# A change to a kernel

A Trainium2 kernel in Tile for eight cores. Each change is traced through the code before it is run; then its result is given, and at the end why.

## The reference

~~~python
import functools
import jax, jax.numpy as jnp
from jax import lax
import numpy as np
D_MODEL = 1024
BATCH = 1
SEQ = 256
DEPTH = 2
N_MIXERS = 2
N_SUB = 3
EPS = 1e-6
HG_KDIM = 128
HG_HEADS = D_MODEL // HG_KDIM
HG_VDIM = D_MODEL // HG_HEADS
HG_F = HG_HEADS * HG_KDIM
HG_CHUNK = 64
GM_FFN = 6 * D_MODEL
GM_HALF = GM_FFN // 2
GM_GROUPS = 8
GM_GDIM = GM_HALF // GM_GROUPS
GM_CHUNK = 128
D_FF = ((8 * D_MODEL // 3 + 127) // 128) * 128
N_HGRN = (DEPTH + 1) // 2
N_GMLP = DEPTH // 2
kernel_name = "hybrid_hgrn2_gmlp_macaron_adaln"
def rms_norm(h, g):
    hf = h.astype(jnp.float32)
    y = hf * lax.rsqrt(jnp.mean(hf * hf, axis=-1, keepdims=True) + EPS)
    return (y * g.astype(jnp.float32)).astype(h.dtype)
def layer_norm(h, g, b):
    hf = h.astype(jnp.float32)
    mu = jnp.mean(hf, axis=-1, keepdims=True)
    d = hf - mu
    y = d * lax.rsqrt(jnp.mean(d * d, axis=-1, keepdims=True) + EPS)
    return (y * g.astype(jnp.float32) + b.astype(jnp.float32)).astype(h.dtype)
def swiglu(h, w_in, w_out):
    a, b = jnp.split(h @ w_in, 2, axis=-1)
    return (jax.nn.silu(a) * b) @ w_out
def hgrn2_mix(h, w_in, w_out, out_norm, lb):
    B, S, _ = h.shape
    f32 = jnp.float32
    proj = h @ w_in
    q, f, i, g = jnp.split(proj, [HG_F, 2 * HG_F, 2 * HG_F + D_MODEL], axis=-1)
    q = jax.nn.silu(q.astype(f32))
    fx = f.astype(f32)
    log_f = jnp.logaddexp(jnp.log(lb), jnp.log1p(-lb) + jax.nn.log_sigmoid(fx))
    k = (1.0 - lb) * jax.nn.sigmoid(-fx)
    nc = S // HG_CHUNK
    def to_chunks(t, d):
        return t.reshape(B, nc, HG_CHUNK, HG_HEADS, d).transpose(1, 0, 3, 2, 4)
    qc = to_chunks(q, HG_KDIM)
    kc = to_chunks(k, HG_KDIM)
    vc = to_chunks(i.astype(f32), HG_VDIM)
    bc = jnp.cumsum(to_chunks(log_f, HG_KDIM), axis=3)
    causal = jnp.tril(jnp.ones((HG_CHUNK, HG_CHUNK), bool))[:, :, None]
    def step(state, inp):
        qb, kb, vb, bb = inp
        o_inter = jnp.einsum('bhtk,bhkv->bhtv', qb * jnp.exp(bb), state)
        diff = bb[:, :, :, None, :] - bb[:, :, None, :, :]
        decay = jnp.exp(jnp.where(causal, diff, -jnp.inf))
        scores = jnp.einsum('bhtk,bhtsk,bhsk->bhts', qb, decay, kb)
        o_intra = jnp.einsum('bhts,bhsv->bhtv', scores, vb)
        b_last = bb[:, :, -1:, :]
        k_dec = kb * jnp.exp(b_last - bb)
        new_state = state * jnp.exp(b_last[:, :, 0, :, None]) + jnp.einsum('bhsk,bhsv->bhkv', k_dec, vb)
        return new_state, o_inter + o_intra
    state0 = jnp.zeros((B, HG_HEADS, HG_KDIM, HG_VDIM), f32)
    _, o = lax.scan(step, state0, (qc, kc, vc, bc))
    o = o.transpose(1, 0, 3, 2, 4).reshape(B, S, HG_HEADS, HG_VDIM)
    gate = jax.nn.silu(g.astype(f32)).reshape(B, S, HG_HEADS, HG_VDIM)
    o = rms_norm(o, out_norm) * gate
    return o.reshape(B, S, D_MODEL).astype(h.dtype) @ w_out
def gmlp_mix(h, w_in, b_in, ln_g, ln_b, w_s, b_s, w_out):
    B, S, _ = h.shape
    z = jax.nn.gelu(h @ w_in + b_in)
    u, v = jnp.split(z, 2, axis=-1)
    v = layer_norm(v, ln_g, ln_b)
    nc = S // GM_CHUNK
    vc = v.reshape(B, nc, GM_CHUNK, GM_GROUPS, GM_GDIM)
    ws = w_s * jnp.tril(jnp.ones((GM_CHUNK, GM_CHUNK), w_s.dtype))[None]
    vm = jnp.einsum('gts,bnsgc->bntgc', ws, vc) + b_s.T[None, None, :, :, None]
    return (u * vm.reshape(B, S, GM_HALF)) @ w_out
def sublayer(x, fn, pre_g, post_g, shift, scale, gate, res_w):
    h = rms_norm(x, pre_g) * (1.0 + scale) + shift
    return x + res_w * gate * rms_norm(fn(h), post_g)
def setup_float32(seed: int = 0) -> dict:
    key = jax.random.key(0)
    ks = jax.random.split(key, 24)
    f32 = jnp.float32
    def nrm(k, shape, s):
        return s * jax.random.normal(k, shape, f32)
    return {
        "x": nrm(ks[0], (BATCH, SEQ, D_MODEL), 1.0),
        "c": nrm(ks[1], (BATCH, D_MODEL), 1.0),
        "ada_w": nrm(ks[2], (DEPTH, D_MODEL, 3 * N_SUB * D_MODEL), 0.5 * D_MODEL ** -0.5),
        "ada_b": nrm(ks[3], (DEPTH, 3 * N_SUB * D_MODEL), 0.02),
        "norm_pre": 1.0 + nrm(ks[4], (DEPTH, N_SUB, D_MODEL), 0.02),
        "norm_post": 1.0 + nrm(ks[5], (DEPTH, N_SUB, D_MODEL), 0.02),
        "ffn_w_in": nrm(ks[6], (DEPTH, 2, D_MODEL, 2 * D_FF), D_MODEL ** -0.5),
        "ffn_w_out": nrm(ks[7], (DEPTH, 2, D_FF, D_MODEL), D_FF ** -0.5),
        "hg_w_in": nrm(ks[8], (N_HGRN, D_MODEL, 2 * HG_F + 2 * D_MODEL), D_MODEL ** -0.5),
        "hg_w_out": nrm(ks[9], (N_HGRN, D_MODEL, D_MODEL), D_MODEL ** -0.5),
        "hg_out_norm": 1.0 + nrm(ks[10], (N_HGRN, HG_VDIM), 0.02),
        "hg_lb": nrm(ks[11], (DEPTH + 1, HG_F), 0.1),
        "gm_w_in": nrm(ks[12], (N_GMLP, D_MODEL, GM_FFN), D_MODEL ** -0.5),
        "gm_b_in": nrm(ks[13], (N_GMLP, GM_FFN), 0.02),
        "gm_ln_g": 1.0 + nrm(ks[14], (N_GMLP, GM_HALF), 0.02),
        "gm_ln_b": nrm(ks[15], (N_GMLP, GM_HALF), 0.02),
        "gm_w_s": nrm(ks[16], (N_GMLP, GM_GROUPS, GM_CHUNK, GM_CHUNK), GM_CHUNK ** -0.5),
        "gm_b_s": 1.0 + nrm(ks[17], (N_GMLP, GM_GROUPS, GM_CHUNK), 0.02),
        "gm_w_out": nrm(ks[18], (N_GMLP, GM_HALF, D_MODEL), GM_HALF ** -0.5),
    }
def reference_float32(x, c, ada_w, ada_b, norm_pre, norm_post, ffn_w_in, ffn_w_out,
              hg_w_in, hg_w_out, hg_out_norm, hg_lb,
              gm_w_in, gm_b_in, gm_ln_g, gm_ln_b, gm_w_s, gm_b_s, gm_w_out):
    B = x.shape[0]
    lb_all = jnp.cumsum(jax.nn.softmax(hg_lb.astype(jnp.float32), axis=0), axis=0)
    cond = jax.nn.silu(c)
    for i in range(DEPTH):
        mod = (cond @ ada_w[i] + ada_b[i]).reshape(B, 3 * N_SUB, D_MODEL)[:, :, None, :]
        j = i // N_MIXERS
        if i % N_MIXERS == 0:
            mixer = functools.partial(hgrn2_mix, w_in=hg_w_in[j], w_out=hg_w_out[j],
                                      out_norm=hg_out_norm[j], lb=lb_all[i])
        else:
            mixer = functools.partial(gmlp_mix, w_in=gm_w_in[j], b_in=gm_b_in[j], ln_g=gm_ln_g[j],
                                      ln_b=gm_ln_b[j], w_s=gm_w_s[j], b_s=gm_b_s[j], w_out=gm_w_out[j])
        fns = (functools.partial(swiglu, w_in=ffn_w_in[i, 0], w_out=ffn_w_out[i, 0]),
               mixer,
               functools.partial(swiglu, w_in=ffn_w_in[i, 1], w_out=ffn_w_out[i, 1]))
        res_ws = (0.5, 1.0, 0.5)
        for s in range(N_SUB):
            x = sublayer(x, fns[s], norm_pre[i, s], norm_post[i, s],
                         mod[:, 3 * s], mod[:, 3 * s + 1], mod[:, 3 * s + 2], res_ws[s])
    return x
_drawn_inputs = setup_float32
def setup_float32(seed=0):
    import zlib
    import numpy as np
    out = dict(_drawn_inputs(seed))
    spreads = {}
    factors = {'norm_pre': 4.254,
     'norm_post': 5.616,
     'hg_out_norm': 7.929,
     'hg_lb': 8.0,
     'gm_b_in': 8.0,
     'gm_ln_g': 8.0,
     'gm_ln_b': 8.0,
     'gm_b_s': 8.0}
    for name, (base, spread) in spreads.items():
        noise = np.random.default_rng([zlib.crc32(name.encode()), seed]).standard_normal(out[name].shape)
        drawn = base * np.exp(spread * noise) if base else spread * noise
        out[name] = __import__('jax').numpy.asarray(drawn.astype(out[name].dtype))
    for name, factor in factors.items():
        out[name] = (out[name] * factor).astype(out[name].dtype)
    return out
def setup_inputs():
    return {k: jnp.asarray(v).astype(jnp.bfloat16) for k, v in setup_float32(0).items()}
def reference(**inputs):
    out = reference_float32(**{k: v.astype(jnp.float32) for k, v in inputs.items()})
    return jax.tree.map(lambda v: v.astype(jnp.bfloat16), out)
~~~

## The kernel

This version passes the check below. Parts that the changes do not touch are left out, as marked.

~~~python
import ml_dtypes
import numpy as np
import concourse.bass as bass
from concourse import mybir
BF = mybir.dt.bfloat16
F32 = mybir.dt.float32
I32 = mybir.dt.int32
ACTF = mybir.ActivationFunctionType
OP = mybir.AluOpType
AX = mybir.AxisListType
ALL = ("core_a", "core_b", "hbm")
EPS = 1e-6
RSQRT_MAGIC = float(0x5F3759DF)
NCH = 8
FF = 352
KT = (128, 128, 96)
GC = 384
BIG = 2.0 ** 62
WINDOW = 3
FREE = 14
def input_shard_spec():
    return {
# ... lines 23 to 33 left out
def _tables():
# ... lines 35 to 37 left out
    G = np.zeros((n, 9, n), np.float32)
    M = np.zeros((n, 8, n), np.float32)
    for l in range(7):
        L = 2 << l
# ... lines 42 to 54 left out
def kernel(tc, ins, outs):
# ... lines 56 to 59 left out
    E = mybir.EngineType
    pe, act, dve, pool, sp = nc.tensor, nc.scalar, nc.vector, nc.gpsimd, nc.sync
# ... lines 62 to 67 left out
    ):
        a2a = [[xp.tile([128, 8, 128], BF, name=f"a2a{s}{h}") for h in range(2)] for s in range(6)]
        agb = [[xp.tile([128, 8, NCH, 16], BF, name=f"ag{s}{h}") for h in range(2)] for s in range(6)]
        modb = [xp.tile([128, 8, 24], F32, name=f"mod{i}") for i in range(6)]
        ag0 = [xp.tile([128, 8, NCH, 16], BF, name=f"agx{h}") for h in range(2)]
        lnst = [xp.tile([128, 8, 3], F32, name=f"lnst{h}") for h in range(2)]
# ... lines 74 to 78 left out
        ):
            sems = list(cc.sems)
            last = [None]
            def mm(*a, **k):
                last[0] = pe.matmul(*a, **k)
            def tr(*a, **k):
                last[0] = pe.transpose(*a, **k)
            def send(dst, src, **pat):
                sem = sems.pop()
                inc = cc.remote_dma_broadcast_einops(dst, src, remote_sem=sem, **pat)
                cc.wait_inc(sem, inc, acquire=[dst])
            flow = []
            queue = []
            def bulk(dst, src):
# ... lines 93 to 96 left out
                if len(flow) >= WINDOW and len(flow) > FREE:
                    tc.add_manual_dep(d.ins, flow[-WINDOW].ins.name, mybir.DependencyInfo(
                        mybir.DependencyClass.Sync, mybir.DependencyReason.DATA), reason="load window")
                if gate[0] is not None:
                    tc.add_manual_dep(d.ins, gate[0].ins.name, mybir.DependencyInfo(
# ... lines 102 to 106 left out
            def pump(n):
                for dst, src in queue[:n]:
                    d = sp.dma_start(out=dst, in_=src)
                    tc.add_manual_dep(d.ins, last[0].ins.name, mybir.DependencyInfo(
                        mybir.DependencyClass.Sync, mybir.DependencyReason.DATA), reason="load pace")
                del queue[:n]
            ada = {}
            def load_ada(i, eng=None):
                ada[i] = wp.tile([128, 3072], BF, name=f"ada{i}", tag="ada", bufs=3)
                src = ins["ada_w"][i // 3, :, (i % 3) * 3072:(i % 3 + 1) * 3072]
                if eng is not None:
                    eng.dma_start(out=ada[i][:], in_=src)
                else:
                    for k in range(4):
                        bulk(ada[i][:, k * 768:(k + 1) * 768], src[:, k * 768:(k + 1) * 768])
            load_ada(0, act)
            c_sb = cp.tile([128, 1], BF, name="c_sb")
            sp.dma_start(out=c_sb[:], in_=ins["c"][0].rearrange("(p o) -> p o", o=1))
            tab = cp.tile([128, 384 + 17 * 128], BF, name="tab")
            sp.dma_start(out=tab[:, 0:384], in_=tab_d[:, 0:384])
            xo = cp.tile([128, 2, 128], BF, name="xo")
            for h in range(2):
                sp.dma_start(out=xo[:, h, :], in_=x[0, bass.ds(pid * 16 + h * 128, 16), :].rearrange("t (c d) -> (t c) d", d=128))
            prm = cp.tile([96, 128], BF, name="prm")
            sp.dma_start(out=prm[0:48, :], in_=ins["norm_pre"].rearrange("l s (c d) -> (l s c) d", d=128))
            sp.dma_start(out=prm[48:96, :], in_=ins["norm_post"].rearrange("l s (c d) -> (l s c) d", d=128))
            adab = [cp.tile([72, 128], BF, name=f"adab{l}") for l in range(2)]
            sp.dma_start(out=adab[0][:], in_=ins["ada_b"][0].rearrange("(c d) -> c d", d=128))
            lbn = cp.tile([128, 3, 128], BF, name="lbn")
# ... lines 136 to 138 left out
            def load_ffn(i):
                l, j = i // 2, i % 2
                wi = wp.tile([128, NCH, 2, FF], BF, name=f"wi{i}", tag="wi", bufs=2)
# ... lines 142 to 151 left out
            def load_out(i):
                l, j = i // 2, i % 2
                wo = wp.tile([128, 3, 1024], BF, name=f"wo{i}", tag="wo", bufs=2)
                for k in range(3):
                    for q in range(2):
                        bulk(wo[0:KT[k], k, q * 512:(q + 1) * 512], ins["ffn_w_out"][l, j, k * 128:k * 128 + KT[k], q * 512:(q + 1) * 512])
                w_out[i] = wo
# ... lines 159 to 163 left out
            onesV = cp.tile([128, 128], BF, name="onesV")
            dve.memset(onesV[:], 1.0 / 128)
            ones1 = cp.tile([128, 128], BF, name="ones1")
            dve.memset(ones1[:], 1.0)
            epsc = cp.tile([128, 1], F32, name="epsc")
            dve.memset(epsc[:], EPS)
            nhalf = cp.tile([128, 1], F32, name="nhalf")
            dve.memset(nhalf[:], -0.5)
            def act_tables(name):
                act.preload_act_table_set(name)
            SILU, LN_EXP, GELU = "silu_and_others", "natural_log_exp_and_others", "gelu_apprx_tanh_and_others"
            identf = cp.tile([128, 128], F32, name="identf")
            statf = cp.tile([128, 128], F32, name="statf")
            act_tables(LN_EXP)
            ce = cp.tile([128, 1], F32, name="ce")
# ... lines 179 to 181 left out
            cond = cp.tile([128, 1], BF, name="cond")
# ... lines 183 to 185 left out
            def warm(dst, n):
                for _ in range(n):
                    mm(dst, ident, ident, start=True, stop=True)
            def idle(q, n):
                warm(pp.tile([128, 128], F32, name="ps_w", tag=f"y{q}")[:], n)
            def ada_mm(i):
                ps = pp.tile([128, 24], F32, name="ps_ada", tag="st")
                for j in range(24):
                    mm(ps[:, j:j + 1], ada[i][:, j * 128:(j + 1) * 128], cond[:], start=True, stop=True)
                sb = wk.tile([128, 24], F32, name="ada_sb")
                act.copy(sb[:], ps[:])
                send(modb[i][:], sb[:], repeat="R p f -> S p R f")
            def rows_to_cols(src, rows, name, tag="st"):
                ps = pp.tile([128, rows], BF, name="ps_rt", tag=tag)
                tr(ps[:], src, tab[0:rows, 0:rows])
                sb = cp.tile([128, rows], F32, name=name)
                dve.tensor_copy(sb[:], ps[:])
                return sb
            coefs = {}
            def mods_dve(i):
                eng = dve if i == 0 else pool
                red = wk.tile([128, 24], F32, name="mods_r")
                dve.tensor_reduce(red[:], modb[i][:].rearrange("p r j -> p j r"), AX.X, OP.add)
                m = cp.tile([128, 24], F32, name=f"mods{i}")
                eng.tensor_tensor(m[:], red[:], adabT[i // 3][:, (i % 3) * 24:(i % 3 + 1) * 24], OP.add)
                ac = wk.tile([128, 2, NCH], F32, name="ac")
                eng.tensor_scalar(m[:, 8:16], m[:, 8:16], 1.0, None, OP.add)
                eng.tensor_tensor(ac[:, 0, :], m[:, 8:16], prmT[:, i * 8:i * 8 + 8], OP.mult)
                eng.tensor_tensor(ac[:, 1, :], m[:, 16:24], prmT[:, 48 + i * 8:56 + i * 8], OP.mult)
                coefs[i] = [ac, m[:, 0:8]]
            def mods_bc(i):
                ac = coefs[i][0]
                acb = wk.tile([128, 2, 16, NCH], F32, name="acb", tag="acb", bufs=1)
                src = ac[:].unsqueeze(2).broadcast_to([128, 2, 16, NCH])
                if i == 1:
                    act.copy(acb[:], src)
                else:
                    pool.tensor_copy(acb[:], src)
                coefs[i].append(acb)
            def mods_pe(i):
                acb = coefs[i][2]
                ps = pp.tile([128, 2, 128], F32, name="ps_ac", tag="st")
                for j in range(2):
                    mm(ps[:, j, :], acb[:, j].rearrange("p t c -> p (t c)"), identf[:], start=True, stop=True)
                tb = wk.tile([128, 2, 128], F32, name="act")
                act.copy(tb[:], ps[:])
                coefs[i] = (tb[:, 0, :], coefs[i][1], tb[:, 1, :])
            def bc_ch(ap):
                return ap.unsqueeze(2).broadcast_to([128, NCH, 16])
            def row_sq(src, ss):
                jk = wk.tile([128, 128], BF, name="c_sq")
                act.activation(jk[:], src, ACTF.Square, accum_out=ss)
            def tok_mean(ss, n, name):
                ps = pp.tile([128, n], F32, name="ps_st", tag="st")
                mm(ps[:], statf[:], ss, start=True, stop=True)
                return ps
            def rsqrt(v, name):
                y = wk.tile([128, 1], F32, name=name)
                pool.tensor_tensor(y[:], v, nhalf[:], OP.pow)
                return y
            h_now = {}
            def publish(s, h, hb):
                buf = agb[s][h] if s >= 0 else ag0[h]
                send(buf[:], hb, repeat="R p c t -> S p R c t")
                h_now[h] = lambda ch: buf[:, :, ch, :]
            def contig(s, h, hc):
                dve.tensor_copy(hc[:].rearrange("p c (r t) -> p r c t", t=16), agb[s][h][:])
            adabT = [None, None]
            xres = [cp.tile([128, 128], F32, name=f"xres{h}") for h in range(2)]
            ss0 = [wk.tile([128, 1], F32, name="c_s0") for h in range(2)]
# ... lines 256 to 258 left out
            vsq = [[cp.tile([128, 1], F32, name=f"vsq{h}{q}") for q in range(2)] for h in range(2)]
            r0 = []
            for h in range(2):
                ps = pp.tile([128, 1], F32, name="ps_r0", tag=f"o{h}")
# ... lines 263 to 271 left out
            for h in range(2):
                xr.append(wk.tile([128, 128], BF, name="c_hs"))
                act.activation(xr[h][:], xo[:, h, :], ACTF.Copy, scale=r0[h][:])
                pt0.append(pp.tile([128, 128], F32, name="ps_pt", tag=f"y{h}"))
# ... lines 276 to 278 left out
            for h in range(2):
                pt = pt0[h][:].rearrange("p (t c) -> p c t", t=16)
                ha = wk.tile([128, NCH, 16], F32, name="c_xa")
                dve.tensor_tensor(ha[:], pt, bc_ch(coefs[0][0][:, 0, :]), OP.mult)
                hb = wk.tile([128, NCH, 16], BF, name="c_hb")
# ... lines 284 to 287 left out
            onm = cp.tile([128, 1], BF, name="onm")
            sp.dma_start(out=onm[:], in_=ins["hg_out_norm"][0].rearrange("(p o) -> p o", o=1))
            load_ada(1)
            hwi = wp.tile([128, NCH, 4, 128], BF, name="hwi")
# ... lines 292 to 297 left out
            hwo = wp.tile([128, 1024], BF, name="hwo")
            bulk(hwo[:], ins["hg_w_out"][0])
            gbu = cp.tile([3, 128], BF, name="gbu")
            sp.dma_start(out=gbu[:], in_=ins["gm_b_in"][0, bass.ds(pid * GC, GC)].rearrange("(a b) -> a b", b=128))
            gbv = cp.tile([1, GC], BF, name="gbv")
            sp.dma_start(out=gbv[:], in_=ins["gm_b_in"][:, bass.ds(pid * GC + 8 * GC, GC)])
            glg = cp.tile([128, GC], BF, name="glg")
            sp.dma_start(out=glg[:], in_=ins["gm_ln_g"].broadcast_to([128, GC]))
            glb = cp.tile([1, GC], BF, name="glb")
            sp.dma_start(out=glb[:], in_=ins["gm_ln_b"][:, :])
            gws = cp.tile([128, 128], BF, name="gws")
            sp.dma_start(out=gws[:], in_=ins["gm_w_s"][0, 0])
            gbs = cp.tile([1, 128], BF, name="gbs")
# ... lines 311 to 317 left out
            gwi = wp.tile([128, NCH, 2, GC], BF, name="gwi")
# ... lines 319 to 321 left out
            gwo = wp.tile([128, 3, 1024], BF, name="gwo")
# ... lines 323 to 327 left out
            lb_max = cp.tile([128, 128], F32, name="lb_mx")
            dve.tensor_tensor(lb_max[:], lbn[:, 0, :], lbn[:, 1, :], OP.max)
            dve.tensor_tensor(lb_max[:], lb_max[:], lbn[:, 2, :], OP.max)
            lb_e = cp.tile([128, 3, 128], F32, name="lb_e")
# ... lines 332 to 339 left out
            def emit_out(s, h, lhs, rhs, parts):
                po = [pp.tile([128, 4, 128], F32, name="ps_o", tag=f"o{b}") for b in range(2)]
                src = wk.tile([128, 8, 16, NCH], BF, name="a2a_src")
                n = len(parts)
                def unit(kt):
                    for b in range(2):
                        for d in range(4):
                            mm(po[b][:, d, :], lhs(kt, b * 4 + d), rhs(kt), start=(kt == 0 and d == 0), stop=(kt == n - 1 and d == 3), skip_group_check=True)
                        if kt < n - 1:
                            continue
                        o_v = po[b][:].rearrange("p c (s t) -> p s t c", t=16)
                        s_v = src[:, :, :, b * 4:b * 4 + 4]
                        if b == 0:
                            dve.tensor_copy(s_v, o_v)
                        else:
                            evac[0] = act.copy(s_v, o_v)
                    if kt == n - 1:
                        send(a2a[s][h][:], src[:].rearrange("p s t c -> p s (t c)"), rearrange="R p S f -> S p R f")
                return [lambda kt=kt: unit(kt) for kt in range(n)]
            def ffn_units(i, s, h):
                hv = h_now[h]
                hid = [wk.tile([128, 128], BF, name=f"hid{j}") for j in range(3)]
                pab = [None] * 3
                def w_unit(j, ab):
                    n = KT[j]
                    if ab == 0:
                        pab[j] = pp.tile([128, 2, 128], F32, name="ps_ab", tag=f"ab{j}")
                    p = pab[j]
                    if j == 0 and ab == 0:
                        warm(p[:, 0, :], 26 if s == 0 and h == 0 else 4)
                    for k in range(NCH):
                        mm(p[0:n, ab, :], w_in[i][:, k, ab, j * 128:j * 128 + n], hv(k), start=(k == 0), stop=(k == NCH - 1))
                def post(j):
                    n, p = KT[j], pab[j]
                    e = wk.tile([128, 128], F32, name="f_e")
                    act.activation(e[0:n, :], p[0:n, 0, :], ACTF.Silu)
                    dve.tensor_tensor(hid[j][0:n, :], e[0:n, :], p[0:n, 1, :], OP.mult)
                o = emit_out(s, h, lambda kt, ch: w_out[i][0:KT[kt], kt, ch * 128:(ch + 1) * 128],
                             lambda kt: hid[kt][0:KT[kt], :], KT)
                u = {f"{'ab'[ab]}{j}": (lambda j=j, ab=ab: w_unit(j, ab)) for j in range(3) for ab in range(2)}
                u.update({f"p{j}": (lambda j=j: post(j)) for j in range(3)})
                u.update({f"w{j}": o[j] for j in range(3)})
                return u
            def hg_setup_b():
                e = hg_keep["e"]
                sm = cp.tile([128, 128], F32, name="lb_s")
# ... lines 386 to 388 left out
                lb = cp.tile([128, 128], F32, name="lb_n")
                dve.tensor_tensor(lb[:], e[:, 0, :], sm[:], OP.mult)
                oml = cp.tile([128, 128], F32, name="oml_n")
                dve.tensor_scalar(oml[:], lb[:], -1.0, 1.0, OP.mult, OP.add)
                lbh = cp.tile([128, 128], BF, name="lb_h")
                dve.tensor_copy(lbh[:], oml[:])
                lbl = cp.tile([128, 128], BF, name="lb_l")
                dve.tensor_tensor(lbl[:], oml[:], lbh[:], OP.subtract)
                hg_keep["hl"] = (lb, lbh, lbl)
            def hg_setup_c():
                lb, lbh, lbl = hg_keep["hl"]
                ps = pp.tile([128, 128], F32, name="ps_lb", tag="st")
                mm(ps[:, 0:1], lbh[:], ident[:, 0:1], start=True, stop=False)
                mm(ps[:, 0:1], lbl[:], ident[:, 0:1], start=False, stop=True)
                omt = cp.tile([128, 1], F32, name="omt")
                dve.tensor_copy(omt[:], ps[:, 0:1])
                onf = cp.tile([128, 1], F32, name="onf")
                dve.tensor_copy(onf[:], onm[:])
                hg_keep["c"] = (lb, omt, onf)
                adabT[1] = rows_to_cols(adab[1][:], 72, "adabT1", "y1")
            def hg_units(s, h):
# ... lines 410 to 412 left out
                def u_hc():
                    t["hc"] = wk.tile([128, NCH, 128], BF, name="h_contig")
                    contig(s - 1, h, t["hc"])
                def u_nat():
                    pfi = pp.tile([128, 2, 128], F32, name="ps_fi", tag="ab0")
                    for k in range(NCH):
                        mm(pfi[:], t["hc"][:, k, :], hwi[:, k, 1:3, :], start=(k == 0), stop=(k == NCH - 1))
                    e = wk.tile([128, 128], F32, name="hg_e", tag="b6")
                    act.activation(e[:], pfi[:, 0, :], ACTF.Exp, scale=-1.0)
                    dve.tensor_scalar(e[:], e[:], BIG, None, OP.min)
                    r = wk.tile([128, 128], F32, name="hg_r", tag="b7")
                    dve.tensor_tensor(r[:], e[:], lb[:], OP.mult)
                    ln1 = wk.tile([128, 128], F32, name="hg_ln1", tag="f_e")
# ... lines 426 to 428 left out
                def u_nat2():
                    r, ln1, pfi = t["r"], t["ln1"], t["pfi"]
                    ln = wk.tile([128, 128], F32, name="hg_ln")
                    dve.tensor_tensor(ln[:], r[:], ln1[:], OP.subtract)
                    hi = wk.tile([128, 128], BF, name="hg_hi")
                    dve.tensor_copy(hi[:], ln[:])
                    lo = wk.tile([128, 128], BF, name="hg_lo")
                    dve.tensor_tensor(lo[:], ln[:], hi[:], OP.subtract)
                    t.update(hi=hi, lo=lo)
                def u_v():
                    v = cp.tile([128, 128], BF, name=f"hg_v{h}")
                    act.copy(v[:], t["pfi"][:, 1, :])
                    t["v"] = v
                def u_tr(j):
                    if j == 0:
                        t["pq"] = pp.tile([128, 3, 128], F32, name="ps_qfg", tag="ab1")
                        t["e3"] = wk.tile([128, 3, 128], F32, name="hg_e3", tag="b3")
                        warm(t["pq"][:, 0, :], 8 if h == 0 else 0)
                    pq = t["pq"]
                    col = (0, 1, 3)[j]
                    for k in range(NCH):
                        mm(pq[:, j, :], hwi[:, k, col, :], hv(k), start=(k == 0), stop=(k == NCH - 1))
                def u_ex():
                    pq, e = t["pq"], t["e3"]
                    act.activation(e[:, 0:3:2, :], pq[:, 0:3:2, :], ACTF.Exp, scale=-1.0)
                    act.activation(e[:, 1, :], pq[:, 1, :], ACTF.Exp)
                def u_r3(a, b):
                    e = t["e3"][:, a:b, :]
                    dve.tensor_scalar(e, e, BIG, None, OP.min)
                    if a == 0:
                        t["r3"] = wk.tile([128, 3, 128], F32, name="hg_r3", tag="b5")
                    r = t["r3"][:, a:b, :]
                    act.activation(r, e, ACTF.Ln, bias=1.0)
                    act.activation(r, r, ACTF.Exp, scale=-1.0)
                def u_arg():
                    pa = [pp.tile([128, 4, 128], F32, name="ps_arg", tag=f"o{b}") for b in range(2)]
                    for b in range(2):
                        for q, w in enumerate((t["hi"], t["lo"])):
                            if b == 0:
                                mm(pa[0][:], w[:], Gt[:, 0:512], start=(q == 0), stop=(q == 1))
                            else:
                                mm(pa[1][:, 0:3, :], w[:], Gt[:, 512:896], start=(q == 0), stop=False, skip_group_check=True)
                                mm(pa[1][:, 3, :], w[:], Gt[:, (7 + h) * 128:(8 + h) * 128], start=False, stop=(q == 1), skip_group_check=True)
                    t["pa"] = pa
                def u_E(b):
                    if b == 0:
                        t["E"] = wk.tile([128, 8, 128], BF, name="hg_E", tag="b0")
                    act.activation(t["E"][:, b * 4:b * 4 + 4, :], t["pa"][b][:], ACTF.Exp)
                def u_qkg():
                    r, pq = t["r3"], t["pq"]
                    kq = wk.tile([128, 2, 128], BF, name="hg_kq")
                    dve.tensor_scalar(kq[:, 0, :], r[:, 1, :], omt[:, 0:1], None, OP.mult)
                    dve.tensor_tensor(kq[:, 1, :], r[:, 0, :], pq[:, 0, :], OP.mult)
                    t.update(kq=kq, kT=kq[:, 0, :], qT=kq[:, 1, :])
                def u_g():
                    r, pq = t["r3"], t["pq"]
                    gT = wk.tile([128, 128], F32, name="hg_gT")
                    dve.scalar_tensor_tensor(gT[:], pq[:, 2, :], onf[:], r[:, 2, :], OP.mult, OP.mult)
                    t["gT"] = gT
                def u_x(b):
                    Ex = t["E"]
                    if b == 0:
                        t["x"] = wk.tile([128, 2, 8, 128], BF, name="hg_x", tag="b1")
                        t["kx"], t["qx"] = t["x"][:, 0], t["x"][:, 1]
                        if h == 0:
                            hg_keep["kx"], hg_keep["v"] = t["kx"], t["v"]
                    sl = slice(b * 4, b * 4 + 4)
                    dve.tensor_tensor(t["x"][:, :, sl, :], Ex[:, sl, :].unsqueeze(1).broadcast_to([128, 2, 4, 128]),
                                      t["kq"][:].unsqueeze(2).broadcast_to([128, 2, 4, 128]), OP.mult)
                def u_sc(b):
                    if b == 0:
                        t["P"] = wk.tile([128, 8, 128], BF, name="hg_P", tag="b2")
                    P, kx, qx = t["P"], t["kx"], t["qx"]
                    psc = pp.tile([128, 4, 128], F32, name="ps_sc", tag=f"o{b}")
                    for j in range(4):
                        l = b * 4 + j
                        if l < 7:
                            mm(psc[:, j, :], kx[:, l, :], qx[:, l, :], start=True, stop=True)
                        else:
                            mm(psc[:, j, :], t["kT"], t["qT"], start=True, stop=True)
                    dve.tensor_tensor(P[:, b * 4:b * 4 + 4, :], psc[:], Mt[:, b * 4:b * 4 + 4, :], OP.mult)
                    if b == 1 and h == 1:
                        pcx = pp.tile([128, 128], F32, name="ps_cx", tag="ab2")
                        mm(pcx[:], hg_keep["kx"][:, 7, :], qx[:, 7, :], start=True, stop=True)
                        Px = wk.tile([128, 128], BF, name="hg_Px")
                        act.copy(Px[:], pcx[:])
                        t["Px"] = Px
                def u_ho():
                    P = t["P"]
                    po = pp.tile([128, 128], F32, name="ps_ho", tag="ab2")
                    if h == 1:
                        mm(po[:], hg_keep["v"][:], t["Px"][:], start=True, stop=False)
                    for l in range(8):
                        mm(po[:], t["v"][:], P[:, l, :], start=(l == 0 and h == 0), stop=(l == 7))
                    osq = wk.tile([128, 128], BF, name="hg_osq")
                    act.activation(osq[:], po[:], ACTF.Square)
                    og = wk.tile([128, 128], F32, name="hg_og", tag="b7")
                    dve.tensor_tensor(og[:], t["gT"][:], po[:], OP.mult)
                    t.update(osq=osq, og=og)
                def u_hn():
                    osq, og = t["osq"], t["og"]
                    pst = pp.tile([128, 128], F32, name="ps_hst", tag="ab2")
                    mm(pst[:], onesV[:], osq[:], start=True, stop=True)
                    lr = wk.tile([128, 128], F32, name="hg_lr", tag="b6")
                    act.activation(lr[:], pst[:], ACTF.Ln, bias=epsc[:])
                    act.activation(lr[:], lr[:], ACTF.Exp, scale=-0.5)
                    oh = wk.tile([128, 128], BF, name="hg_oh")
                    dve.tensor_tensor(oh[:], og[:], lr[:], OP.mult)
                    t["oh"] = oh
                u = dict(hc=u_hc, nat=u_nat, nat2=u_nat2, v=u_v, ex=u_ex, r3=lambda: u_r3(0, 3), E0=lambda: u_E(0), E1=lambda: u_E(1), x0=lambda: u_x(0), x1=lambda: u_x(1), gt=u_g, q=lambda: u_tr(0), g=lambda: u_tr(2), f=lambda: u_tr(1), arg=u_arg, qkg=u_qkg,
                         sc0=lambda: u_sc(0), sc1=lambda: u_sc(1), ho=u_ho, hn=u_hn)
                (u["out"],) = emit_out(
                    s, h, lambda kt, ch: hwo[:, ch * 128:(ch + 1) * 128], lambda kt: t["oh"][:], (128,))
                return u
            gm = {}
            def gm_setup(i):
                if i == 0:
                    gm["bu"] = rows_to_cols(gbu[:], 3, "gm_bu", "y0")
                    ps = pp.tile([128, 128], BF, name="ps_wsT", tag="st")
                    tr(ps[:], gws[:], ident)
                    wsT = cp.tile([128, 128], BF, name="wsT")
                    dve.tensor_tensor(wsT[:], tri, ps[:], OP.mult)
                    gm["wsT"] = wsT
                    return
                ps2 = pp.tile([1, 128], F32, name="ps_wsum", tag="y1")
                mm(ps2[:], ones1[:, 0:1], gm["wsT"][:], start=True, stop=True)
                wsr = cp.tile([1, 128], F32, name="wsr")
                dve.tensor_copy(wsr[:], ps2[:])
                wsh = cp.tile([1, 128], BF, name="wsh")
                dve.tensor_copy(wsh[:], wsr[:])
                wsl = cp.tile([1, 128], BF, name="wsl")
                dve.tensor_tensor(wsl[:], wsr[:], wsh[:], OP.subtract)
                gm["rows"] = (wsh, wsl)
            def gm_units(s, h):
                t = {}
                hv = h_now[h]
                def u_hc():
                    t["hc"] = wk.tile([128, NCH, 128], BF, name="h_contig")
                    contig(s - 1, h, t["hc"])
                def u_v():
                    pv = pp.tile([128, GC], F32, name="ps_v", tag="ab0")
                    for k in range(NCH):
                        mm(pv[:], t["hc"][:, k, :], gwi[:, k, 1, :], start=(k == 0), stop=False)
                    mm(pv[:], ones1[0:1, :], gbv[:], start=False, stop=True)
                    t["pv"] = pv
                def u_vg():
                    pv = t["pv"]
                    vg = wk.tile([128, GC], BF, name="gm_vg", tag="b0")
                    act.activation(vg[:], pv[:], ACTF.Gelu_apprx_tanh)
                    st = wk.tile([128, 6], F32, name="gm_bn")
                    dve.bn_stats(st[:], vg[:])
                    mv = wk.tile([128, 2], F32, name="gm_mv")
                    dve.bn_aggr(mv[:], st[:])
                    tp = wk.tile([128, 3], F32, name="gm_tp")
# ... lines 583 to 587 left out
                def u_u(j):
                    if j == 0:
                        t["pu"] = pp.tile([128, 3, 128], F32, name="ps_u", tag="ab1")
                        t["uT"] = wk.tile([128, 3, 128], BF, name="gm_uT", tag="b3")
                        if h == 0:
                            warm(t["pu"][:, 0, :], 8)
                    pu, uT = t["pu"], t["uT"]
                    for k in range(NCH):
                        mm(pu[:, j, :], gwi[:, k, 0, j * 128:(j + 1) * 128], hv(k), start=(k == 0), stop=(k == NCH - 1))
                def u_ug():
                    for j in range(3):
                        act.activation(t["uT"][:, j, :], t["pu"][:, j, :], ACTF.Gelu_apprx_tanh, bias=gm["bu"][:, j:j + 1])
                def u_b():
                    wsh, wsl = gm["rows"]
                    t["psp"] = pp.tile([128, 3, 128], F32, name="ps_sp", tag="ab2")
                    for j in range(3):
                        gl = glb[:, j * 128:(j + 1) * 128]
                        mm(t["psp"][:, j, :], gl, wsh[:], start=(j == 0), stop=False, skip_group_check=True)
                        mm(t["psp"][:, j, :], gl, wsl[:], start=False, stop=False, skip_group_check=True)
                        mm(t["psp"][:, j, :], ones1[0:1, :], gbs[:], start=False, stop=False, skip_group_check=True)
                def u_ln():
                    mv = wk.tile([128, 2], F32, name="gm_mv2")
                    dve.bn_aggr(mv[:], lnst[h][:].rearrange("p r f -> p (r f)"))
                    dve.tensor_scalar(mv[:, 1:2], mv[:, 1:2], EPS, None, OP.add)
                    rs = rsqrt(mv[:, 1:2], "gmr")[:]
                    t.update(mv=mv, rs=rs)
                def u_vh():
                    mv = t["mv"]
                    vh = wk.tile([128, GC], BF, name="gm_vh", tag="b5")
                    dve.scalar_tensor_tensor(vh[:], t["vg"][:], mv[:, 0:1], glg[:], OP.subtract, OP.mult)
                    t["vh"] = vh
                def u_wr():
                    wr = wk.tile([128, 128], BF, name="gm_wr")
                    dve.tensor_scalar(wr[:], gm["wsT"][:], t["rs"], None, OP.mult)
                    t["wr"] = wr
                def u_sp():
                    hid = wk.tile([128, 3, 128], BF, name="gm_hid", tag="b6")
                    for j in range(3):
                        mm(t["psp"][:, j, :], t["vh"][:, j * 128:(j + 1) * 128], t["wr"][:], start=False, stop=True, skip_group_check=True)
                    for j in range(3):
                        dve.tensor_tensor(hid[:, j, :], t["uT"][:, j, :], t["psp"][:, j, :], OP.mult)
                    t["hid"] = hid
                u = dict(hc=u_hc, v=u_v, vg=u_vg, ug=u_ug, u0=lambda: u_u(0), u1=lambda: u_u(1), u2=lambda: u_u(2), b=u_b, ln=u_ln, vh=u_vh, wr=u_wr, sp=u_sp)
                o = emit_out(s, h, lambda kt, ch: gwo[:, kt, ch * 128:(ch + 1) * 128], lambda kt: t["hid"][:, kt, :], (128,) * 3)
                u.update(o0=o[0], o1=o[1], o2=o[2])
                return u
            xb = [cp.tile([128, 128], BF, name=f"xb{h}") for h in range(2)]
            def chain_segs(s, h):
                t = {}
                C = coefs[s][2]
                v_old, v_new = vsq[h][s % 2], vsq[h][(s + 1) % 2]
                def c_y():
                    py = pp.tile([128, 128], F32, name="ps_y", tag=f"y{h}")
                    for r in range(8):
                        mm(py[:], a2a[s][h][:, r, :], ident, start=(r == 0), stop=(r == 7))
                    ss = wk.tile([128, 3], F32, name="c_ss")
                    row_sq(py[:], ss[:, 0:1])
                    t.update(ss=ss, py=py)
                def c_d():
                    ss, py = t["ss"], t["py"]
                    yc = wk.tile([128, 128], F32, name="c_yc")
                    dve.tensor_tensor(yc[:], C, py[:], OP.mult)
                    if s < 5:
                        jk = wk.tile([128, 128], F32, name="c_jk")
                        dve.tensor_tensor_reduce(jk[:], xres[h][:], yc[:], 2.0, 0.0, OP.mult, OP.add, ss[:, 1:2])
                        if (s, h) in ((0, 1), (1, 0)):
                            j2 = wk.tile([128, 128], F32, name="c_jk")
# ... lines 655 to 658 left out
                def c_s():
                    ss = t["ss"]
                    ps = tok_mean(ss[:, 0:1], 1, "rp")
                    v = wk.tile([128, 1], F32, name="rpv")
                    dve.tensor_scalar(v[:], ps[:], EPS, None, OP.add)
                    t["r"] = rsqrt(v[:], "rp")
                    if s < 5:
                        q = wk.tile([128, 1], F32, name="c_q")
                        dve.reciprocal(q[:], v[:])
                        t["q"] = q
                def c_m():
                    r = t["r"][:]
                    if s == 5:
                        xb = wk.tile([128, 128], BF, name="c_xb")
                        dve.scalar_tensor_tensor(xb[:], t["yc"][:], r, xres[h][:], OP.mult, OP.add)
                        send(agb[s][h][:].rearrange("p r c t -> p r (c t)"), xb[:], repeat="R p f -> S p R f")
                        return
                    ps = tok_mean(t["ss"][:, 1:3], 2, "rq")
                    w = wk.tile([128, 1], F32, name="c_w")
                    dve.scalar_tensor_tensor(w[:], ps[:, 1:2], t["q"][:], v_old[:], OP.mult, OP.add)
                    dve.scalar_tensor_tensor(v_new[:], ps[:, 0:1], r, w[:], OP.mult, OP.add)
                    t["rq"] = rsqrt(v_new[:], "rq")
                def c_x():
                    dve.scalar_tensor_tensor(xres[h][:], t["yc"][:], t["r"][:], xres[h][:], OP.mult, OP.add)
                    xa = wk.tile([128, 128], F32, name="c_xa")
                    dve.tensor_tensor(xa[:], xres[h][:], coefs[s + 1][0], OP.mult)
                    t["xa"] = xa
                def c_h():
                    hs = wk.tile([128, 128], BF, name="c_hs")
                    dve.tensor_scalar(hs[:], t["xa"][:], t["rq"][:], None, OP.mult)
                    t["hs"] = hs
                def c_t():
                    pt = pp.tile([128, 128], F32, name="ps_pt", tag=f"y{h}")
                    mm(pt[:], t["hs"][:], ident, start=True, stop=True)
                    hb = wk.tile([128, NCH, 16], BF, name="c_hb")
                    dve.tensor_tensor(hb[:], pt[:].rearrange("p (t c) -> p c t", t=16), bc_ch(coefs[s + 1][1]), OP.add)
                    publish(s, h, hb[:])
                return dict(Y=c_y, D=c_d, S=c_s, M=c_m, W=c_x, H=c_h, T=c_t)
            def final(h):
                src = agb[5][h][:].rearrange("p r c t -> p r (c t)")
                dst = out[0, h * 128:(h + 1) * 128, :].rearrange("(r t) (c d) -> (t c) r d", t=16, d=128)
                d = sp.dma_start(out=dst, in_=src)
                if h == 0:
                    tc.add_manual_dep(d.ins, evac[0].ins.name, mybir.DependencyInfo(
                        mybir.DependencyClass.Sync, mybir.DependencyReason.DATA), reason="queue order")
            def run(order, *dicts, **fns):
                table = {}
                for d in dicts:
                    table.update(d)
                table.update(fns)
                for n in order.split():
                    if n.isdigit():
                        pump(int(n))
                    elif n[0] == "K":
                        idle(int(n[1]), int(n[2:]))
                    elif n in table:
                        table[n]()
            def pre(p, d):
                return {p + k: v for k, v in d.items()}
            def mods_fns(i):
                return dict(AD=lambda: ada_mm(i), MD=lambda: mods_dve(i), MB=lambda: mods_bc(i), MP=lambda: mods_pe(i))
            def ffn(i, s, c, orders, **fns):
                for h in range(2):
                    run(orders[h], ffn_units(i, s, h), c, fns)
                    c = chain_segs(s, h)
                return c
            PLAIN = ("a0 4 b0 p0 Y 3 a1 D S b1 M W H a2 b2 p1 p2 w0 T MD MB {0} w1 w2",
                     "MP a0 4 b0 p0 Y 3 a1 D S b1 M W H a2 b2 p1 p2 w0 T {1} w1 w2 AD")
            def plain(g0="", g1=""):
                return [o.format(g0, g1) for o in PLAIN]
            c = ffn(0, 0, {}, ("a0 a1 a2 LB b0 p0 b1 p1 b2 p2 LC MP0 w0 w1 w2 AD",
                               "a0 b0 p0 Y a1 D S MD MB b1 M MP W H a2 b2 p1 p2 w0 T w1 w2"),
                    MP0=lambda: mods_pe(0), LB=hg_setup_b, LC=hg_setup_c, **mods_fns(1))
            act_tables(LN_EXP)
            u = hg_units(1, 0)
            run("q hc nat 5 g f Y ex 5 nat2 r3 arg S D M K036 qkg E0 E1 v x0 W H x1 T sc0 sc1 K008 gt", u, c, mods_fns(2))
            w = hg_units(1, 1)
            run("5 2hc 1ho 2q 1hn 2nat 1out 2g 2f 2ex 2nat2 AD 2arg K112 4 2r3 2E0 2E1 2qkg 2x0", pre("1", u), pre("2", w), mods_fns(2))
            c = chain_segs(1, 0)
            run("Y 5 2v 2x1 D S MD MB 2sc0 M MP 2sc1 W H K124 T 2gt 2ho 2hn K012 2out 4", pre("2", w), c, mods_fns(2))
            act_tables(SILU)
            c = chain_segs(1, 1)
            def both(i):
                f, g = mods_fns(i + 1), mods_fns(i + 2)
                return dict(f, AD=g["AD"])
            o = plain("G0", "G1")
            c = ffn(1, 2, c, (o[0].replace("a0 4 b0", "a0 7 b0 A3"), o[1]), G0=lambda: gm_setup(0), G1=lambda: gm_setup(1), A3=mods_fns(3)["AD"], **both(2))
            c = ffn(2, 3, c, plain(), **both(3))
            act_tables(GELU)
            u = gm_units(4, 0)
            run("u0 4 hc v vg Y u1 S D 4 u2 ug ln M W b K016 vh H wr T MD MB", u, c, mods_fns(5))
            w = gm_units(4, 1)
            run("1sp 1o0 1o1 1o2 2u0 2hc MP 2v 4 2vg 2u1", pre("1", u), pre("2", w), mods_fns(5))
            c = chain_segs(4, 0)
            run("Y D S 2u2 2ug 2ln M 2b K126 2vh 2wr W H T 2sp 2o0 2o1 2o2", pre("2", w), c, mods_fns(5))
            act_tables(SILU)
            c = chain_segs(4, 1)
            pump(99)
            c = ffn(3, 5, c, ("a0 b0 p0 Y a1 D S b1 M W H a2 b2 p1 p2 w0 T w1 w2", "a0 b0 p0 Y a1 D S b1 p1 M a2 b2 p2 w0 w1 w2"))
            final(0)
            run("Y D S M", c)
            final(1)
~~~

## The check

Each version is built for the chip and then run in the instruction-level simulator with its race detector on. The run must end, and the outputs must be finite and agree with the reference within bounds. A version can fail by a data race, a semaphore race, a deadlock, NaN or inf, wrong values, a read of memory that it has not written, or a refusal by the build. The simulator fills memory that was never written with NaN and refuses most reads of bytes that still belong to an earlier tile. Tile gives a tile its slot at its first write; tiles of one tag take their slots in the order in which the code first writes them, while other ready work may be reordered; a deadlock over slots is found when the kernel is built.

## Change 1, to the kernel above

~~~diff
--- before.py
+++ after.py
@@ -357,7 +357,6 @@
                         send(a2a[s][h][:], src[:].rearrange("p s t c -> p s (t c)"), rearrange="R p S f -> S p R f")
                 return [lambda kt=kt: unit(kt) for kt in range(n)]
             def ffn_units(i, s, h):
-                hv = h_now[h]
                 hid = [wk.tile([128, 128], BF, name=f"hid{j}") for j in range(3)]
                 pab = [None] * 3
                 def w_unit(j, ab):
@@ -368,7 +367,7 @@
                     if j == 0 and ab == 0:
                         warm(p[:, 0, :], 26 if s == 0 and h == 0 else 4)
                     for k in range(NCH):
-                        mm(p[0:n, ab, :], w_in[i][:, k, ab, j * 128:j * 128 + n], hv(k), start=(k == 0), stop=(k == NCH - 1))
+                        mm(p[0:n, ab, :], w_in[i][:, k, ab, j * 128:j * 128 + n], h_now[h](k), start=(k == 0), stop=(k == NCH - 1))
                 def post(j):
                     n, p = KT[j], pab[j]
                     e = wk.tile([128, 128], F32, name="f_e")
@@ -498,7 +497,7 @@
                 def u_sc(b):
                     if b == 0:
                         t["P"] = wk.tile([128, 8, 128], BF, name="hg_P", tag="b2")
-                    P, kx, qx = t["P"], t["kx"], t["qx"]
+                    kx, qx = t["kx"], t["qx"]
                     psc = pp.tile([128, 4, 128], F32, name="ps_sc", tag=f"o{b}")
                     for j in range(4):
                         l = b * 4 + j
@@ -506,13 +505,15 @@
                             mm(psc[:, j, :], kx[:, l, :], qx[:, l, :], start=True, stop=True)
                         else:
                             mm(psc[:, j, :], t["kT"], t["qT"], start=True, stop=True)
-                    dve.tensor_tensor(P[:, b * 4:b * 4 + 4, :], psc[:], Mt[:, b * 4:b * 4 + 4, :], OP.mult)
+                    t[f"psc{b}"] = psc
                     if b == 1 and h == 1:
                         pcx = pp.tile([128, 128], F32, name="ps_cx", tag="ab2")
                         mm(pcx[:], hg_keep["kx"][:, 7, :], qx[:, 7, :], start=True, stop=True)
                         Px = wk.tile([128, 128], BF, name="hg_Px")
                         act.copy(Px[:], pcx[:])
                         t["Px"] = Px
+                def u_P(b):
+                    dve.tensor_tensor(t["P"][:, b * 4:b * 4 + 4, :], t[f"psc{b}"][:], Mt[:, b * 4:b * 4 + 4, :], OP.mult)
                 def u_ho():
                     P = t["P"]
                     po = pp.tile([128, 128], F32, name="ps_ho", tag="ab2")
@@ -536,7 +537,7 @@
                     dve.tensor_tensor(oh[:], og[:], lr[:], OP.mult)
                     t["oh"] = oh
                 u = dict(hc=u_hc, nat=u_nat, nat2=u_nat2, v=u_v, ex=u_ex, r3=lambda: u_r3(0, 3), E0=lambda: u_E(0), E1=lambda: u_E(1), x0=lambda: u_x(0), x1=lambda: u_x(1), gt=u_g, q=lambda: u_tr(0), g=lambda: u_tr(2), f=lambda: u_tr(1), arg=u_arg, qkg=u_qkg,
-                         sc0=lambda: u_sc(0), sc1=lambda: u_sc(1), ho=u_ho, hn=u_hn)
+                         P0=lambda: u_P(0), P1=lambda: u_P(1), sc0=lambda: u_sc(0), sc1=lambda: u_sc(1), ho=u_ho, hn=u_hn)
                 (u["out"],) = emit_out(
                     s, h, lambda kt, ch: hwo[:, ch * 128:(ch + 1) * 128], lambda kt: t["oh"][:], (128,))
                 return u
@@ -624,10 +625,12 @@
                     hid = wk.tile([128, 3, 128], BF, name="gm_hid", tag="b6")
                     for j in range(3):
                         mm(t["psp"][:, j, :], t["vh"][:, j * 128:(j + 1) * 128], t["wr"][:], start=False, stop=True, skip_group_check=True)
+                    t["hid"] = hid
+                def u_sh():
+                    hid = t["hid"]
                     for j in range(3):
                         dve.tensor_tensor(hid[:, j, :], t["uT"][:, j, :], t["psp"][:, j, :], OP.mult)
-                    t["hid"] = hid
-                u = dict(hc=u_hc, v=u_v, vg=u_vg, ug=u_ug, u0=lambda: u_u(0), u1=lambda: u_u(1), u2=lambda: u_u(2), b=u_b, ln=u_ln, vh=u_vh, wr=u_wr, sp=u_sp)
+                u = dict(hc=u_hc, v=u_v, vg=u_vg, ug=u_ug, u0=lambda: u_u(0), u1=lambda: u_u(1), u2=lambda: u_u(2), b=u_b, ln=u_ln, vh=u_vh, wr=u_wr, sp=u_sp, sh=u_sh)
                 o = emit_out(s, h, lambda kt, ch: gwo[:, kt, ch * 128:(ch + 1) * 128], lambda kt: t["hid"][:, kt, :], (128,) * 3)
                 u.update(o0=o[0], o1=o[1], o2=o[2])
                 return u
@@ -731,26 +734,31 @@
                     MP0=lambda: mods_pe(0), LB=hg_setup_b, LC=hg_setup_c, **mods_fns(1))
             act_tables(LN_EXP)
             u = hg_units(1, 0)
-            run("q hc nat 5 g f Y ex 5 nat2 r3 arg S D M K036 qkg E0 E1 v x0 W H x1 T sc0 sc1 K008 gt", u, c, mods_fns(2))
+            run("q hc nat 5 g f Y ex 5 nat2 r3 S arg D M E0 qkg E1 v x0 W x1 sc0 H T P0 sc1 P1 gt", u, c, mods_fns(2))
             w = hg_units(1, 1)
-            run("5 2hc 1ho 2q 1hn 2nat 1out 2g 2f 2ex 2nat2 AD 2arg K112 4 2r3 2E0 2E1 2qkg 2x0", pre("1", u), pre("2", w), mods_fns(2))
+            run("5 2hc 1ho 2q 1hn 2nat 1out 2g 2f 2ex 2nat2 AD 2arg 4 2r3", pre("1", u), pre("2", w), mods_fns(2))
             c = chain_segs(1, 0)
-            run("Y 5 2v 2x1 D S MD MB 2sc0 M MP 2sc1 W H K124 T 2gt 2ho 2hn K012 2out 4", pre("2", w), c, mods_fns(2))
+            f0 = ffn_units(1, 2, 0)
+            run("Y MD 2E0 2qkg 2E1 D S 2x0 MB M 5 2v 2x1 MP 2sc0 W H T 2P0 2sc1 2P1 2gt 2ho 2hn Fa0 Fb0 2out 4", pre("2", w), pre("F", f0), c, mods_fns(2))
             act_tables(SILU)
             c = chain_segs(1, 1)
             def both(i):
                 f, g = mods_fns(i + 1), mods_fns(i + 2)
                 return dict(f, AD=g["AD"])
             o = plain("G0", "G1")
-            c = ffn(1, 2, c, (o[0].replace("a0 4 b0", "a0 7 b0 A3"), o[1]), G0=lambda: gm_setup(0), G1=lambda: gm_setup(1), A3=mods_fns(3)["AD"], **both(2))
+            f = dict(G0=lambda: gm_setup(0), G1=lambda: gm_setup(1), A3=mods_fns(3)["AD"], **both(2))
+            run(o[0].replace("a0 4 b0", "7 A3"), f0, c, f)
+            c = chain_segs(2, 0)
+            run(o[1], ffn_units(1, 2, 1), c, f)
+            c = chain_segs(2, 1)
             c = ffn(2, 3, c, plain(), **both(3))
             act_tables(GELU)
             u = gm_units(4, 0)
-            run("u0 4 hc v vg Y u1 S D 4 u2 ug ln M W b K016 vh H wr T MD MB", u, c, mods_fns(5))
+            run("u0 4 hc v vg Y u1 S D 4 u2 ug ln vh M b wr W H sp T sh MD MB", u, c, mods_fns(5))
             w = gm_units(4, 1)
-            run("1sp 1o0 1o1 1o2 2u0 2hc MP 2v 4 2vg 2u1", pre("1", u), pre("2", w), mods_fns(5))
+            run("1o0 1o1 1o2 2u0 2hc MP 2v 4 2vg 2u1", pre("1", u), pre("2", w), mods_fns(5))
             c = chain_segs(4, 0)
-            run("Y D S 2u2 2ug 2ln M 2b K126 2vh 2wr W H T 2sp 2o0 2o1 2o2", pre("2", w), c, mods_fns(5))
+            run("Y D S 2u2 2ug 2ln 2vh M 2b 2wr W H 2sp T 2sh 2o0 2o1 2o2", pre("2", w), c, mods_fns(5))
             act_tables(SILU)
             c = chain_segs(4, 1)
             pump(99)
~~~

### Trace

1. The hunks in order.
 - `ffn_units`: the captured `hv` goes, and `h_now[h](k)` is looked up at each matmul.
 - `u_sc`: the masking multiply moves to a new `u_P(b)`. The PSUM tile (tag `o0`/`o1`) is kept in `t["psc0"]`/`t["psc1"]`, and P (tag b2) is now first written in `u_P`.
 - The `u` dict gains P0 and P1.
 - `u_sp`: the multiplies into `hid` (b6) move to `u_sh`.
 - Run strings: the K idles are removed, S moves before D in the first hgrn run, and 2E0 2qkg 2E1 2x0 move to the third hgrn run. `Fa0 Fb0` of ffn(1,2,0) come before `2out 4`. ffn(1,2) is unrolled by hand. `sp`/`vh`/`sh` are reordered in the two gmlp chain runs.

2. Does the late lookup of `h_now[h]` give another buffer? In an h=0 run, c is the chain of h=1, whose T writes `h_now[1]`. In an h=1 run, c is chain(s,0), which writes `h_now[0]`. For f0, `Fa0` follows T of chain_segs(1,0), so `h_now[0]` is `agb[1][0]`. The remaining a1, b1, a2, b2 run beside chain_segs(1,1), which sets only `h_now[1]`. chain_segs(2,0) republishes index 0 only in the next run. Every trip reads the intended buffer. The early construction of f0, before T, is the reason for the lazy lookup, and it works.

3. First hgrn run: "... r3 S arg D M E0 qkg E1 v x0 W x1 sc0 H T P0 sc1 P1 gt". Does S before D break anything? `c_s` reads `ss[:, 0:1]`, written by `row_sq` in Y. D writes column 1, and M reads 1:3 after D. M needs `t["q"]` and `t["r"]` from S and `v_old`; all precede it. Part of `c_d` is left out, but D still comes after Y and before M.

4. Names in that run. x0 with h=0 stores `t["v"]`, and v precedes it. E0 and E1 follow arg, x0 follows E0 and qkg, and x1 follows E1. qkg needs r3 and pq, both earlier. sc0 (l=0..3) uses the first half of x. sc1 uses l=4..6 and kT/qT, after x1. P0 reads `t["psc0"]`, set by sc0; P1 reads `t["psc1"]`. W, H, T need `coefs[1]`, finished by MP in the earlier ffn run. gt reads pq and r3. All names are present.

5. PSUM banks with P delayed. o0: pa[0] until E0, then psc0 until P0, then `1out` po[0]. o1: pa[1] until E1, then psc1 until P1, then po[1]. Could sc1 overwrite psc0? No: `tag=f"o{b}"` gives another slot. T uses y1, where py was last read by D. PE order is sc0, T, sc1; T waits on hs, which comes from DVE work ahead of P0, and sc1 waits on x1, also ahead. No circle forms.

6. The multiply's operands: `psc` in PSUM fp32, `Mt` in SBUF, output in SBUF. Only one PSUM input, which the Trainium skill requires of a VectorE instruction. The same holds in `u_sh` (uT SBUF, psp PSUM).

7. Second hgrn run: 1ho reads P after P0 and P1. 1out writes o0/o1, is evacuated by DVE and ACT, and 2arg takes them. pa of h=1 then stays live into the third run until 2E0/2E1. Does anything between want o0 or o1? AD takes "st", Y takes y0, MD takes none. The next taker is 2sc0, after 2E0. This slot chain is linear.

8. Third hgrn run, "Y MD 2E0 2qkg 2E1 D S 2x0 MB M 5 2v 2x1 MP 2sc0 W H T 2P0 2sc1 2P1 2gt 2ho 2hn Fa0 Fb0 2out 4". MD reads `modb[2]`, sent by AD in the previous run. MB then MP precede W, which reads `coefs[2][0]`. 2x0 does not need v for h=1. `t["Px"]` comes from 2sc1, before 2ho, and `hg_keep["kx"]` from the first run. "st" serves S, M, MP in order, each drained by a DVE or ACT read.

9. `Fa0` opens ab0. Its former holder is pfi of h=1, whose last reader is 2v, earlier. Fb0 writes `p[0:n, 1, :]` of the same bank with start=True. That clears bits only, and a0's group is finished, so its data stays. p0 in the next run reads both through the shared `pab`. ab1 remains pq until 2gt and is only taken by a1 later. ab2 goes pcx, ps_ho, ps_hst, then a2.

10. Does PE stall for ever on Fa0, which waits for `agb[1][0]` from all cores? Each core's send in T depends on Y, D, S, M, W, H, not on 2out. 2out behind Fb0 feeds only `a2a[1][1]`, read by chain_segs(1,1). No cycle between cores.

11. f0 creates its po tiles (o0, o1) and `a2a_src` before w's out writes. Slots come at the first write, and w0 runs after 2out, so code order of first writes is 2out then w0. No inversion.

12. Is wi1 in SBUF's program order before Fa0? Pumps before it: 5+5+5+4+5 = 24 queue entries; formerly 28 before a0 and 35 before b0. A matmul traced before its load would read unwritten bytes. The queue's filling lines (bulk, load_ffn, and the calls near the weights) are left out. A bound: A3 needs ada3 (4 entries) and wants 7 instead of 4 pumps, so it plausibly ends at entry 33 to 35 and starts about 29 to 31. If wo1's 6 entries lie just before it, wi1 ends near 23 to 25 or sooner. The printed lines give no violation, yet this stays open.

13. "7 A3 p0 Y 3 ...": the replace matches "a0 4 b0", leaving p0 after the pumps. The total of pumps is unchanged (7+3, 4+3). The unrolled code reproduces `ffn`: run h=0, chain_segs(2,0), run h=1 with the same f dict, chain_segs(2,1). `act_tables(SILU)` still precedes p0; a0 and b0 are matmuls only, and all Exp units remain under LN_EXP.

14. gmlp: "u2 ug ln vh M b wr W H sp T sh". vh needs mv from ln and vg. wr needs rs. b opens psp with start at j=0, and sp accumulates after b, vh and wr. sh reads psp and uT (from ug). o0 in the next run reads hid, written by sh. `1sp` is dropped there, so there is no double accumulation. For h=1: "2ln 2vh M 2b 2wr W H 2sp T 2sh 2o0": 2b takes ab2 after h=0's sh read it. The b6 order is sh, then 2sh.

15. Removed idles: `warm` tiles on y0/y1 were never read, so no wait carrying data goes with them.

16. Weighing: names, slots, banks and cross-core order close. The riskiest new access is Fa0/Fb0 reading wi1 after only 24 pumped entries, which unseen lines decide; on the buffer side, `h_now[h]` at run time after T closes it. If it failed, it would be an unwritten read. The forecast is a pass.

Verdict before the run: it passes the check (chance of passing: 77 in 100).

### Result

The version passed the check.

## Why change 1 passed

A near version gave wrong values:

~~~text
AssertionError: relative error 3.326481e-01 > 2e-2
assert 0.33264805144344706 < 0.02
~~~

From that version to this one:

~~~diff
--- before.py
+++ after.py
@@ -358,5 +358,4 @@
                 return [lambda kt=kt: unit(kt) for kt in range(n)]
             def ffn_units(i, s, h):
-                hv = h_now[h]
                 hid = [wk.tile([128, 128], BF, name=f"hid{j}") for j in range(3)]
                 pab = [None] * 3
@@ -369,5 +368,5 @@
                         warm(p[:, 0, :], 26 if s == 0 and h == 0 else 4)
                     for k in range(NCH):
-                        mm(p[0:n, ab, :], w_in[i][:, k, ab, j * 128:j * 128 + n], hv(k), start=(k == 0), stop=(k == NCH - 1))
+                        mm(p[0:n, ab, :], w_in[i][:, k, ab, j * 128:j * 128 + n], h_now[h](k), start=(k == 0), stop=(k == NCH - 1))
                 def post(j):
                     n, p = KT[j], pab[j]
~~~

The weakest place is the early construction `f0 = ffn_units(1, 2, 0)`. It stands before the run whose `T`, from `chain_segs(1, 0)`, calls `publish(1, 0, ...)` and sets `h_now[0]` to read `agb[1][0]`. `Fa0` and `Fb0` follow that `T`. The lookup `h_now[h](k)` inside `w_unit` happens when each matmul is issued, so it finds `agb[1][0]`. The remaining units of `f0` run beside `chain_segs(1, 1)`, which sets only `h_now[1]`. `chain_segs(2, 0)` rebinds index 0 only in the next run.

The near version differs only in `hv = h_now[h]`, captured while `f0` was built. At that moment `h_now[0]` still pointed to `agb[0][0]`, published by `chain_segs(0, 0)`. That buffer is fully written and belongs to its own tile, so nothing is NaN; no race is reported either. The feed-forward product for half 0 simply used the input of the hgrn sublayer instead of its own. That fits the message, `0.33264805144344706 < 0.02` failing.

In the kernel before the change the capture was harmless, because `ffn` called `ffn_units` after the run that published. The deciding rule is from the code: a Python capture fixes a buffer at construction, not at emission.

On a chip. No chip run of this version is shown, and a pass in the simulator leaves that open.

The trace in hindsight. The forecast was right, and step 2 decided it: it placed `Fa0` after `T` and named the early construction of `f0` as the reason for the lazy lookup.

Step 1 is false in "S moves before D in the first hgrn run": the old order already read `arg S D M`, and S moves ahead of `arg`. Step 3 argues from that same supposed move.

Step 12 rested on left-out queue lines and guessed entry positions; its counts of 24, 28 and 35 recount correctly. The pass settles its doubt in the simulator: wi1 was in order before `Fa0`.

To carry over. When a builder function is called earlier than before, list every value it captures at construction and check that the line that rebinds it does not run between construction and use.
